# A change to a kernel

A Trainium2 kernel in raw Bass. Each change is traced through the code before it is run; then its result is given, and at the end why.

## The inputs

From the reference program:

~~~python
D_MODEL = 1024
BATCH = 1
SEQ = 1024
DEPTH = 1
D_MIX = D_MODEL
ROPE_THETA = 500000.0
Q_BLOCK = 128
NSA_HEADS = 8
NSA_KV_GROUPS = 2
NSA_HPG = NSA_HEADS // NSA_KV_GROUPS
NSA_HEAD_DIM = 64
NSA_ROPE_DIM = NSA_HEAD_DIM // 4
CMP_BLOCK = 32
CMP_STRIDE = 16
CMP_HIDDEN = 4 * NSA_HEAD_DIM
SLC_BLOCK = 64
SLC_TOPK = 16
WINDOW = 512
FORCE_SCORE = 1e9
MLA_HEADS = 8
MLA_NOPE_DIM = 64
MLA_ROPE_DIM = 32
MLA_V_DIM = 64
MLA_Q_RANK = 384
MLA_KV_RANK = 256
D_FF = 2816
ALPHA = (2.0 * DEPTH) ** 0.25
BETA = (8.0 * DEPTH) ** -0.25
N_MOD = 9
EPS = 1e-5
NSA_Q = NSA_HEADS * NSA_HEAD_DIM
NSA_KV = NSA_KV_GROUPS * NSA_HEAD_DIM
NSA_GATE = 3 * NSA_HEADS
IN_SIZES = [NSA_Q] + [NSA_KV] * 6 + [NSA_GATE, MLA_Q_RANK, MLA_KV_RANK, MLA_ROPE_DIM]
D_IN = sum(IN_SIZES)
kernel_name = "hymba_nsa_mla_macaron_deepnorm_adaln"
_drawn_inputs = setup_inputs
def setup_inputs(seed: int = 0) -> dict:
    key = jax.random.key(seed)
    ks = jax.random.split(key, 24)
    n = lambda k, shape, s: jax.random.normal(k, shape, jnp.float32) * s
    L = DEPTH
    return {
        "x": n(ks[0], (BATCH, SEQ, D_MODEL), 1.0),
        "c": n(ks[1], (BATCH, D_MODEL), 1.0),
        "w_ada": n(ks[2], (L, D_MODEL, N_MOD * D_MODEL), 0.25 * D_MODEL ** -0.5),
        "b_ada": n(ks[3], (L, N_MOD * D_MODEL), 0.01),
        "ln_g": 1.0 + n(ks[4], (L, 3, D_MODEL), 0.02),
        "ln_b": n(ks[5], (L, 3, D_MODEL), 0.02),
        "ffn1_wg": n(ks[6], (L, D_MODEL, D_FF), D_MODEL ** -0.5),
        "ffn1_wu": n(ks[7], (L, D_MODEL, D_FF), D_MODEL ** -0.5),
        "ffn1_wd": n(ks[8], (L, D_FF, D_MODEL), BETA * D_FF ** -0.5),
        "w_in": n(ks[9], (L, D_MODEL, D_IN), D_MODEL ** -0.5),
        "cmp_k_pos": n(ks[10], (L, CMP_BLOCK, NSA_HEAD_DIM), 0.02),
        "cmp_k_w1": n(ks[11], (L, CMP_BLOCK * NSA_HEAD_DIM, CMP_HIDDEN), (CMP_BLOCK * NSA_HEAD_DIM) ** -0.5),
        "cmp_k_w2": n(ks[12], (L, CMP_HIDDEN, NSA_HEAD_DIM), CMP_HIDDEN ** -0.5),
        "cmp_v_pos": n(ks[13], (L, CMP_BLOCK, NSA_HEAD_DIM), 0.02),
        "cmp_v_w1": n(ks[14], (L, CMP_BLOCK * NSA_HEAD_DIM, CMP_HIDDEN), (CMP_BLOCK * NSA_HEAD_DIM) ** -0.5),
        "cmp_v_w2": n(ks[15], (L, CMP_HIDDEN, NSA_HEAD_DIM), CMP_HIDDEN ** -0.5),
        "mla_q_norm": 1.0 + n(ks[16], (L, MLA_Q_RANK), 0.02),
        "mla_kv_norm": 1.0 + n(ks[17], (L, MLA_KV_RANK), 0.02),
        "mla_w_uq": n(ks[18], (L, MLA_Q_RANK, MLA_HEADS * (MLA_NOPE_DIM + MLA_ROPE_DIM)), MLA_Q_RANK ** -0.5),
        "mla_w_ukv": n(ks[19], (L, MLA_KV_RANK, MLA_HEADS * (MLA_NOPE_DIM + MLA_V_DIM)), MLA_KV_RANK ** -0.5),
        "w_out": n(ks[20], (L, D_MIX, D_MODEL), BETA * D_MIX ** -0.5),
        "ffn2_wg": n(ks[21], (L, D_MODEL, D_FF), D_MODEL ** -0.5),
        "ffn2_wu": n(ks[22], (L, D_MODEL, D_FF), D_MODEL ** -0.5),
        "ffn2_wd": n(ks[23], (L, D_FF, D_MODEL), BETA * D_FF ** -0.5),
    }
def setup_inputs(seed=0):
    import zlib
    import numpy as np
    out = dict(_drawn_inputs(seed))
    spreads = {}
    factors = {'b_ada': 7.767,
     'cmp_k_pos': 50.813,
     'cmp_k_w1': 3.713,
     'cmp_k_w2': 3.694,
     'cmp_v_pos': 64.0,
     'mla_q_norm': 8.0,
     'mla_kv_norm': 8.0}
    for name, (base, spread) in spreads.items():
        noise = np.random.default_rng([zlib.crc32(name.encode()), seed]).standard_normal(out[name].shape)
        drawn = base * np.exp(spread * noise) if base else spread * noise
        out[name] = __import__('jax').numpy.asarray(drawn.astype(out[name].dtype))
    for name, factor in factors.items():
        out[name] = (out[name] * factor).astype(out[name].dtype)
    return out
~~~

## The kernel

This version passes the check below. Parts that the changes do not touch are left out, as marked.

~~~python
from contextlib import ExitStack
import concourse.bass as bass
from concourse import mybir
F32 = mybir.dt.float32
F32R = mybir.dt.float32r
ALU = mybir.AluOpType
ACT = mybir.ActivationFunctionType
AX = mybir.AxisListType.X
P = 128
HALF = 512
T = 1024
D = 1024
TT = T // P
DC = D // P
D_FF = 2816
FC = D_FF // P
N_MOD = 9
EARLY = 2
LATE = N_MOD - EARLY
ALPHA = 2.0 ** 0.25
EPS = 1e-5
HD = 64
# ... lines 23 to 33 left out
COL_KR = COL_CKV + KV_RANK
ROPE_N = 16
ROPE_M = 32
D_IN = COL_KR + ROPE_M
LATENTS = ((COL_CQ, Q_RANK), (COL_CKV, KV_RANK))
MD = HD + ROPE_M
COL_QM = HEADS * HD
# ... lines 41 to 52 left out
class Scope:
    finished = []
    def __init__(self, nc, stage, side="left"):
        self.nc, self.stage, self.side, self.stack, self.sems = nc, stage, side, ExitStack(), []
# ... lines 57 to 59 left out
    def __exit__(self, *a):
        Scope.finished += self.sems
        return self.stack.__exit__(*a)
    def sb(self, name, shape, dt=F32):
        return self.stack.enter_context(self.nc.sbuf_tensor(f"{self.stage}_{name}", shape, dt, side=self.side))
    def ps(self, name, shape):
        return self.stack.enter_context(self.nc.psum_tensor(f"{self.stage}_{name}", shape, F32))
    def sem(self, name):
        self.sems.append(self.nc.alloc_semaphore(f"{self.stage}_{name}"))
        return self.sems[-1]
    def block(self):
        return self.stack.enter_context(self.nc.Block())
def constants(nc, ident, ones):
    with Scope(nc, "const") as s:
        filled = s.sem("filled")
        block = s.block()
        @block.gpsimd
        def _(pool):
            pool.memset(ones[:, :], 1.0)
            pool.memset(ident[:, :], 0.0).then_inc(filled, 1)
            pool.wait_ge(filled, 1)
            pool.affine_select(out=ident[:, :], in_=ident[:, :], compare_op=ALU.not_equal, fill=1.0,
                               base=0, pattern=[[-1, P]], channel_multiplier=1)
def column_sums(pe, ones, part, vectors, cols, done):
    for at, n in enumerate(vectors):
        for cc in range(DC):
            last = pe.matmul(cols[:, at, cc:cc + 1], part[:, n, cc * P:(cc + 1) * P], ones[:, 0:1], start=True, stop=True)
    last.then_inc(done, 1)
def row_sums(pe, ones, part, vectors, rows, done):
    for at, n in enumerate(vectors):
        for h in range(2):
# ... lines 91 to 105 stand in the diff
        block = s.block()
        w_src = w_ada[0].rearrange("(p k) n -> p k n", k=DC)
        b_src = b_ada.rearrange("l (v n) -> l v n", n=D)
        @block.sync
        def _(sp):
# ... lines 111 to 129 stand in the diff
            pool.memset(part_late[:, :, :], 0.0).then_inc(zeroed, 1)
        @block.scalar
        def _(act):
            act.wait_ge(c_in, 16)
            act.activation(silu_c[:, :], c_col[:, :], ACT.Silu).then_inc(silu_done, 1)
            act.wait_ge(norm_turned, 1)
            act.activation(norm_cols[:, :, :, :].rearrange("p a n c -> p (a n c)"), norm_ps[:, :], ACT.Copy)
            act.wait_ge(summed, 1)
            act.activation(shift[:, 0, :], cols[:, 0, :], ACT.Identity)
            act.activation(scale[:, 0, :], cols[:, 1, :], ACT.Identity, bias=ones[:, 0:1])
        @block.vector
        def _(dve):
            dve.wait_ge(silu_done, 1)
# ... lines 143 to 153 stand in the diff
        @block.tensor
        def _(pe):
            pe.wait_ge(norm_in, 32)
            pe.transpose(norm_ps[:, :], norm_rows[:, :], ident[0:2 * 3 * DC, 0:2 * 3 * DC]).then_inc(norm_turned, 1)
            pe.wait_ge(w_used, EARLY * DC)
            column_sums(pe, ones, part, (0, 1), cols, summed)
class Turn:
    SLOTS = 4
    def __init__(self, s, banks, units, ident):
        self.banks, self.units, self.ident = banks, units, ident
        self.u = s.sb("u", [P, self.SLOTS, HALF])
        self.tp = s.ps("tp", [P, banks, HALF])
        self.turned, self.placed, self.lo_done = s.sem("turned"), s.sem("placed"), s.sem("lo_done")
        self.hi_act, self.hi_dve = s.sem("hi_act"), s.sem("hi_dve")
        plain = units[0][3] is None
# ... lines 169 to 173 left out
    def pe(self, pe, m):
        if m >= self.banks:
            pe.wait_ge(self.bank_read, m - self.banks + 1)
        for i, tile in enumerate(self.units[m][0]):
            t = pe.transpose(self.bank(m)[:, i * P:(i + 1) * P], tile, self.ident[:, :])
        t.then_inc(self.turned, 1)
    def act(self, act, m):
        tiles, hi, lo, scale, shift = self.units[m]
        u = self.u[:, m % self.SLOTS, :]
        act.wait_ge(self.turned, m + 1)
        if scale is None:
# ... lines 185 to 188 left out
        if shift is None:
            act.activation(u, self.bank(m), ACT.Copy, scale=scale).then_inc(self.placed, 1)
        else:
            act.activation(u, self.bank(m), ACT.Identity, scale=scale, bias=shift).then_inc(self.placed, 1)
# ... lines 193 to 195 left out
    def dve(self, dve, m):
        tiles, hi, lo, scale, shift = self.units[m]
        u = self.bank(m) if scale is None else self.u[:, m % self.SLOTS, :]
        if self.by_act[m]:
            dve.wait_ge(self.hi_act, self.made[m])
        else:
            dve.wait_ge(self.placed, m + 1)
            dve.tensor_copy(hi, u).then_inc(self.hi_dve, 1)
            dve.wait_ge(self.hi_dve, self.made[m])
        dve.tensor_tensor(lo, u, hi.bitcast(F32), ALU.subtract).then_inc(self.lo_done, 1)
def row_units(x, scale, shift, u_hi, u_lo):
    units = []
    for h in range(2):
        for c in range(DC):
            cols = slice(h * HALF, (h + 1) * HALF)
# ... lines 211 to 217 stand in the diff
        @block.sync
        def _(sp):
            ahead(sp)
            if reload is not None:
                for i in range(TT):
                    sp.dma_start(reload[0][:, i, :], reload[1][i * P:(i + 1) * P, :]).then_inc(reload[2], 16)
# ... lines 224 to 229 stand in the diff
            for m in range(len(turn.units)):
                turn.act(act, m)
        @block.vector
        def _(dve):
            for m in range(len(turn.units)):
                turn.dve(dve, m)
class Residual:
    def __init__(self, s, norm_rows):
        self.norm_rows = norm_rows
        self.ticks = s.sem("ticks")
        if norm_rows is not None:
            self.gain, self.offset = s.sb("gain", [P, D]), s.sb("offset", [P, D])
            self.rows_in = s.sem("rows_in")
    def load(self, sp):
        if self.norm_rows is not None:
            for place, rows in zip((self.gain, self.offset), self.norm_rows):
                sp.dma_start(place[:, :], rows.to_broadcast([P, D])).then_inc(self.rows_in, 16)
    def grow(self, dve, x_sb, i):
        x = x_sb[:, i, :]
        if self.norm_rows is None:
# ... lines 250 to 256 left out
    def ends(self, i):
        return i + 1 if self.norm_rows is None else 2 * i + 2
LATE_TILES = DC // 2
class HiddenWeights:
    def __init__(self, s, wg, wu, wd):
        self.raw = {k: s.sb(f"w{k}_raw", [P, DC, P]) for k in "gud"}
        self.landed = {k: s.sem(f"w{k}_landed") for k in "gud"}
        self.src = {k: a[0].rearrange("(c p) n -> p c n", p=P) for k, a in (("g", wg), ("u", wu))}
        self.src["d"] = wd[0].rearrange("(f p) n -> f p n", p=P)
    def load(self, sp, k, f):
        if k == "d":
            at = self.src["d"][bass.ts(f, 1)].rearrange("a p n -> p (a n)")
            sp.dma_start(self.raw["d"][:, :, :].rearrange("p c n -> p (c n)"), at).then_inc(self.landed["d"], 16)
        else:
            sp.dma_start(self.raw[k][:, :, :], self.src[k][:, :, bass.ts(f, P)]).then_inc(self.landed[k], 16)
    def ahead(self, sp):
        for k in "gud":
            self.load(sp, k, 0)
def swiglu(nc, stage, weights, gate_dram, x_sb, u_hi, u_lo, norm_rows=None, late=None):
    with Scope(nc, stage) as s:
        raw, landed = weights.raw, weights.landed
        hi = {k: s.sb(f"w{k}_hi", [P, DC, P], F32R) for k in "gud"}
        lo = {k: s.sb(f"w{k}_lo", [P, DC, P], F32R) for k in "gud"}
        wd_gated = s.sb("wd_gated", [P, D])
        gate = s.sb("gate", [P, D])
# ... lines 282 to 295 left out
        if late is not None:
            w_ada, silu_c, ones, part_late = late
            gate_summed = s.sem("gate_summed")
            ada = s.sb("ada", [P, 2, D])
            ada_in, weighed = [s.sem(f"ada_in{n}") for n in range(2)], s.sem("weighed")
            ada_src = w_ada[0].rearrange("(p k) n -> p k n", k=DC)
            parts = part_late[:, :, :].rearrange("p v n -> p (v n)")
        block = s.block()
# ... lines 304 to 312 left out
        def late_steps(eng, one, rest):
            if late is None:
# ... lines 315 to 320 left out
            if rest is not None:
# ... lines 322 to 331 left out
        def _(sp):
            def load(f):
                for k in "gud":
                    sp.wait_ge(gated if k == "d" else split[k], f)
                    weights.load(sp, k, f)
            if gate_dram is not None:
                sp.dma_start(gate[:, :], gate_dram.to_broadcast([P, D])).then_inc(gate_in, 16)
            residual.load(sp)
            load(1)
            with sp.Fori(2, FC) as f:
                load(f)
        @block.gpsimd
        def _(pool):
            def bring(f, parity):
                if isinstance(f, int):
                    for k in range(DC if f == 0 else 0):
                        if k >= 2:
                            pool.wait_ge(weighed, k - 1)
                        pool.dma_start(ada[:, k % 2, :], ada_src[:, k, EARLY * D:(EARLY + 1) * D]).then_inc(ada_in[k % 2], 16)
                    return
                for j in range(LATE_TILES):
                    pool.wait_ge(weighed, f * LATE_TILES + (j - 1))
                    at = ada_src[:, parity * LATE_TILES + j, bass.ds(EARLY * D + (f - parity) * (D // 2), D)]
                    pool.dma_start(ada[:, j % 2, :], at).then_inc(ada_in[j % 2], 16)
            if late is not None:
                late_steps(pool, bring, None)
        @block.scalar
        def _(act):
# ... lines 360 to 368 left out
            def step(f, parity):
                act.wait_ge(landed["u"], f * 16 + 16)
# ... lines 371 to 377 left out
                if not_last(f):
                    act.wait_ge(landed["g"], f * 16 + 32)
# ... lines 380 to 384 left out
            act.wait_ge(landed["g"], 16)
# ... lines 386 to 393 left out
        def _(dve):
# ... lines 395 to 397 left out
            def gate_down(f):
                dve.wait_ge(landed["d"], f * 16 + 16)
# ... lines 400 to 423 left out
            def weigh_gate():
                for k in range(DC):
# ... lines 426 to 428 left out
                    dve.scalar_tensor_tensor(out=part_late[:, 0, :], in0=ada[:, k % 2, :], scalar=silu_c[:, k:k + 1],
                                             in1=part_late[:, 0, :], op0=ALU.mult, op1=ALU.add).then_inc(weighed, 1)
            def weigh(f, parity, tiles):
                acc = parts[:, bass.ds((f - parity) * (D // 2), D)]
# ... lines 433 to 516 left out
class Normalise:
    def __init__(self, s, x_sb):
        self.x_sb = x_sb
# ... lines 520 to 531 left out
    def statistics(self, dve, i):
        for h in range(2):
            dve.bn_stats(self.stats[:, i, h, :], self.x_sb[:, i, h * HALF:(h + 1) * HALF]).then_inc(self.halved, 1)
# ... lines 535 to 549 left out
    def apply(self, act, i):
# ... lines 551 to 554 left out
        act.activation(x, x, ACT.Identity, scale=self.rstd[:, i:i + 1], bias=self.minus_mean[:, i:i + 1]).then_inc(self.normed, 1)
def norm_turn(nc, stage, x_sb, n, norm_cols, shift, scale, ident, u_hi, u_lo, ahead, late=None):
    with Scope(nc, stage) as s:
# ... lines 558 to 561 left out
        if late is not None:
            ones, part_late, gate_dram, shifts, scales = late
            gate = s.sb("gate", [P, 2, D])
            cols = s.ps("cols", [P, 4, DC])
            rows = s.ps("rows", [P, 2, D])
# ... lines 567 to 569 left out
        block = s.block()
        @block.sync
        def _(sp):
            ahead(sp)
            if late is not None:
                sp.wait_ge(gate_made, 2)
                sp.dma_start(gate_dram.unsqueeze(0), gate[0:1, :, :]).then_inc(gate_out, 16)
                sp.wait_ge(gate_out, 16)
        @block.tensor
        def _(pe):
            if late is not None:
                column_sums(pe, ones, part_late, (1, 2, 4, 5), cols, cols_summed)
            for half in range(2):
                pe.wait_ge(norm.normed, (half + 1) * TT // 2)
                for m in range(half * DC, (half + 1) * DC):
                    turn.pe(pe, m)
                if half == 0 and late is not None:
                    row_sums(pe, ones, part_late, (3, 6), rows, rows_summed)
        @block.scalar
        def _(act):
            norm.root(act, 0)
            for i in range(TT):
                norm.apply(act, i)
                if i == 2 and late is not None:
                    act.wait_ge(cols_summed, 1)
                    for m in range(2):
                        act.activation(shifts[:, m + 1, :], cols[:, 2 * m, :], ACT.Identity).then_inc(cols_out, 1)
                        act.activation(scales[:, m + 1, :], cols[:, 2 * m + 1, :], ACT.Identity, bias=ones[:, 0:1]).then_inc(cols_out, 1)
# ... lines 598 to 601 left out
            for m in range(TT // 2, len(turn.units)):
                turn.act(act, m)
                if m == TT and late is not None:
                    act.wait_ge(rows_summed, 1)
                    for n, part in enumerate((1.0, 0.5)):
                        act.activation(gate[0:1, n, :], rows[0:1, n, :], ACT.Copy, scale=part, bias=part).then_inc(gate_made, 1)
        @block.vector
        def _(dve):
            norm.begin(dve)
            for i in range(TT):
                norm.factor(dve, i)
                if i == 3:
                    if late is not None:
                        dve.wait_ge(cols_out, 4)
                    dve.tensor_tensor(gain[:, :], norm_cols[:, 0, n, :], scale, ALU.mult).then_inc(folded, 1)
                    dve.tensor_tensor(offset[:, :], norm_cols[:, 1, n, :], scale, ALU.mult).then_inc(offset_scaled, 1)
                    dve.wait_ge(offset_scaled, 1)
                    dve.tensor_tensor(offset[:, :], offset[:, :], shift, ALU.add).then_inc(folded, 1)
                if i >= TT // 2 + 1:
                    turn.dve(dve, i - TT // 2 - 1)
            for m in range(TT // 2 - 1, len(turn.units)):
                turn.dve(dve, m)
def norm_out(nc, stage, x_sb, g_dram, b_dram, out_dram):
    with Scope(nc, stage) as s:
# ... lines 626 to 629 left out
        block = s.block()
        @block.sync
        def _(sp):
            sp.dma_start(g_row[:, :], g_dram.to_broadcast([P, D])).then_inc(rows_in, 16)
            sp.dma_start(b_row[:, :], b_dram.to_broadcast([P, D])).then_inc(rows_in, 16)
            for i in range(TT):
                sp.wait_ge(shifted, i + 1)
                sp.dma_start(out_dram[0, i * P:(i + 1) * P, :], x_sb[:, i, :]).then_inc(stored, 16)
            sp.wait_ge(stored, 16 * TT)
        @block.scalar
        def _(act):
            norm.root(act, 0)
            for i in range(TT):
                norm.apply(act, i)
        @block.vector
        def _(dve):
            def scale_tile(i):
                if i == 0:
                    dve.wait_ge(rows_in, 32)
                dve.wait_ge(norm.normed, i + 1)
                dve.tensor_tensor(x_sb[:, i, :], x_sb[:, i, :], g_row[:, :], ALU.mult).then_inc(scaled, 1)
            norm.begin(dve)
            for i in range(TT):
                norm.factor(dve, i)
                if i:
                    scale_tile(i - 1)
            scale_tile(TT - 1)
        @block.gpsimd
        def _(pool):
            pool.wait_ge(rows_in, 32)
            for i in range(TT):
                pool.wait_ge(scaled, i + 1)
                pool.tensor_tensor(x_sb[:, i, :], x_sb[:, i, :], b_row[:, :], ALU.add).then_inc(shifted, 1)
class Chunks:
    SLOTS = 4
    def __init__(self, s, w_dram, width, gate_dram=None):
        self.width, self.gate_dram = width, gate_dram
        self.raw = s.sb("w_raw", [P, self.SLOTS, width])
        self.landed = [s.sem(f"w_landed{k}") for k in range(self.SLOTS)]
# ... lines 669 to 672 left out
    def load(self, sp, n, c):
        k = c % self.SLOTS
        sp.dma_start(self.raw[:, k, :], self.src[:, c, bass.ds(n * self.width, self.width)]).then_inc(self.landed[k], 16)
    def ahead(self, sp):
# ... lines 677 to 680 left out
def project(nc, stage, chunks, blocks, u_hi, u_lo, out, out_in=None, beside=None):
    slots, width, gated_too = chunks.SLOTS, chunks.width, chunks.gate_dram is not None
    raw, landed = chunks.raw, chunks.landed
    with Scope(nc, stage) as s:
        hi = s.sb("w_hi", [P, slots, width], F32R)
        lo = s.sb("w_lo", [P, slots, width], F32R)
        if beside is not None:
            x_sb, norm_rows, x_dram, x_out, table = beside
            residual = Residual(s, norm_rows)
            rope = RopeSparse(s)
        acc = s.ps("acc", [P, TT, HALF])
        gated, hi_ready, split = s.sem("gated"), s.sem("hi_ready"), s.sem("split")
        used, row_done, taken = s.sem("used"), s.sem("row_done"), s.sem("taken")
        block = s.block()
# ... lines 695 to 722 left out
        def _(sp):
            def load(n, first=0):
                for c in range(first, DC):
                    sp.wait_ge(split, n * DC + c - slots + 1)
                    chunks.load(sp, n, c)
            load(0, slots)
            if beside is not None:
                residual.load(sp)
                for i in range(TT):
                    sp.wait_ge(residual.ticks, residual.ends(i))
                    sp.dma_start(x_dram[i * P:(i + 1) * P, :], x_sb[:, i, :]).then_inc(x_out, 16)
            steps(sp, load, True)
            if beside is not None:
                sp.wait_ge(x_out, 16 * TT)
        @block.scalar
        def _(act):
            def make_hi(n, c):
                k = c % slots
                if not gated_too:
                    act.wait_ge(landed[k], (n * 2 + c // slots) * 16 + 16)
# ... lines 743 to 757 left out
        def _(dve):
            def make_lo(n, c):
                k = c % slots
                if gated_too:
                    dve.wait_ge(landed[k], (n * 2 + c // slots) * 16 + 16)
# ... lines 763 to 774 left out
            def take(n):
                if gated_too:
                    if n == 0:
                        dve.wait_ge(*out_in)
                    for i in range(TT):
                        dve.wait_ge(row_done, n * TT + i + 1)
                        at = out[:, i, bass.ds(n * width, width)]
                        dve.tensor_tensor(at, at, acc[:, i, 0:width], ALU.add).then_inc(taken, 1)
# ... lines 783 to 788 left out
        def _(pe):
            def one(n):
                for c in range(DC):
                    pe.wait_ge(split, n * DC + c + 1)
                    for i in range(TT):
                        if c == 0 and later(n, 0):
                            pe.wait_ge(taken, (n - 1) * TT + i + 1)
                        for m, (u, w) in enumerate(((u_hi, hi), (u_hi, lo), (u_lo, hi))):
                            last = pe.matmul(acc[:, i, 0:width], u[:, c, i * P:(i + 1) * P], w[:, c % slots, :],
                                             start=(c == 0 and m == 0), stop=(c == DC - 1 and m == 2))
                        if c == DC - 1:
                            last.then_inc(row_done, 1)
                    if c < DC - 1:
                        last.then_inc(used, 1)
            steps(pe, one)
def rope_rows(eng, at, heads, half, cos, sin, tmp, ticks):
    sem, n = ticks
# ... lines 806 to 823 left out
        half = ROPE_N // 2
# ... lines 825 to 834 left out
        half = ROPE_M // 2
# ... lines 836 to 839 left out
def sparse_inputs(nc, stage, h, table, gates, ident, pos, w1, w2, k_hi, k_lo, v, kc_hi, kc_lo, vc, rstd):
    with Scope(nc, stage) as s:
# ... lines 842 to 859 left out
        w_in, w2_in, pos_in, padded = [s.sem(f"w_in{n}") for n in range(2)], s.sem("w2_in"), s.sem("pos_in"), s.sem("padded")
# ... lines 861 to 864 left out
        block = s.block()
# ... lines 866 to 869 left out
        def _(sp):
            for kv in range(2):
                sp.dma_start(w1_sb[:, kv, :, :], w1[kv][0].rearrange("(a p) n -> p a n", p=P)).then_inc(w_in[kv], 16)
                if kv == 0:
                    with nc.allow_non_contiguous_dma(reason="two small tables of positions, their dimension on partitions"):
                        for n in range(2):
                            sp.dma_start(pos_sb[:, n, :], pos[n][0].rearrange("(a j) d -> (j d) a", j=2)).then_inc(pos_in, 16)
                for twice in range(2):
                    sp.dma_start(w2_sb[:, kv, :, twice * HD:(twice + 1) * HD],
                                 w2[kv][0].rearrange("(m p) d -> p m d", p=P)).then_inc(w2_in, 16)
        @block.tensor
        def _(pe):
# ... lines 882 to 889 left out
            for kv in range(2):
                pe.wait_ge(w_in[kv], 16)
# ... lines 892 to 912 left out
        def _(pool):
            pool.memset(blocks[:, :, :, :, N_CMP:CMP_PAD], 0.0).then_inc(padded, 1)
            for i in range(TT):
                rope.tile(pool, h, table, i)
        @block.scalar
        def _(act):
# ... lines 919 to 930 left out
            for br in range(2):
                for g in range(GROUPS):
                    rows = h[:, :, col_v[br] + g * HD:col_v[br] + (g + 1) * HD]
                    act.activation(v[:, br, g, :, 0:HD], rows, ACT.Copy).then_inc(v_hi_done, 1)
# ... lines 935 to 944 left out
            for n, (col, rank) in enumerate(LATENTS):
                act.activation(root[:, n, :], sums[:, n, :], ACT.Sqrt, scale=1.0 / rank, bias=eps[:, 0:1]).then_inc(rooted, 1)
# ... lines 947 to 955 left out
        def _(dve):
# ... lines 957 to 972 left out
            for n, (br, g) in enumerate((br, g) for br in range(2) for g in range(GROUPS)):
                dve.wait_ge(v_hi_done, n + 1)
                rows = h[:, :, col_v[br] + g * HD:col_v[br] + (g + 1) * HD]
# ... lines 976 to 983 left out
def masks(nc, stage, ident, ident_r, causal, window, compressed):
    with Scope(nc, stage) as s:
        width = 2 * P + TT * CMP_PAD
        m = s.sb("m", [P, width])
        zeroed, cut, copied = s.sem("zeroed"), s.sem("cut"), s.sem("copied")
        block = s.block()
        @block.gpsimd
        def _(pool):
            pool.memset(m[:, :], 0.0).then_inc(zeroed, 1)
            pool.wait_ge(zeroed, 1)
            pool.affine_select(out=m[:, 0:P], in_=m[:, 0:P], compare_op=ALU.is_ge, fill=MASKED, base=0,
                               pattern=[[-1, P]], channel_multiplier=1).then_inc(cut, 1)
            pool.affine_select(out=m[:, P:2 * P], in_=m[:, P:2 * P], compare_op=ALU.is_gt, fill=MASKED, base=0,
                               pattern=[[1, P]], channel_multiplier=-1).then_inc(cut, 1)
            last = m[:, 2 * P:width].rearrange("p (i n) -> p i n", n=CMP_PAD)
            pool.affine_select(out=last, in_=last, compare_op=ALU.is_ge, fill=MASKED, base=1 - CMP_BLOCK,
                               pattern=[[P, TT], [-CMP_STRIDE, CMP_PAD]], channel_multiplier=1).then_inc(cut, 1)
        @block.vector
        def _(dve):
            dve.tensor_copy(ident_r[:, :], ident[:, :])
            dve.wait_ge(cut, 3)
            dve.tensor_copy(causal[:, :], m[:, 0:P])
            dve.tensor_copy(window[:, :], m[:, P:2 * P])
            dve.tensor_copy(compressed[:, :, :], m[:, 2 * P:width].rearrange("p (i n) -> p i n", n=CMP_PAD))
class LatentWeights:
# ... lines 1009 to 1015 left out
    def ahead(self, sp):
# ... lines 1017 to 1019 left out
        with self.nc.allow_non_contiguous_dma(reason="two norms' gains, one column each chunk"):
            for place, row in ((self.gain[:, 0:q_chunks], self.q_norm), (self.gain[:, q_chunks:], self.kv_norm)):
                sp.dma_start(place, row[0].rearrange("(c p) -> p c", p=P)).then_inc(self.gain_in, 16)
def latent_inputs(nc, stage, h, table, ident, weights, q_hi, q_lo, kv_hi, kv_lo, ukv_hi, ukv_lo, v):
    with Scope(nc, stage) as s:
# ... lines 1025 to 1044 left out
        block = s.block()
# ... lines 1046 to 1051 left out
        def _(act):
            for kind, n in order:
                if kind == "w":
                    raw, hi, lo, c, landed = chunks[n]
                    act.wait_ge(landed, 16)
                    act.activation(hi[:, c, :], raw[:, c, :], ACT.Copy).then_inc(hi_ready, 1)
                elif kind == "u":
                    if n == 0:
                        act.wait_ge(weights.gain_in, 32)
                    turn.act(act, n)
                else:
                    act.wait_ge(v_done, n + 1)
                    act.activation(v[:, :, n, 0:HD], v_ps[:, n % 3, :].rearrange("p (h d) -> p h d", d=HD), ACT.Copy).then_inc(v_hi_done, 1)
            for n in range(2 * TT):
                i, e = divmod(n, 2)
                act.wait_ge(q_done, n + 1)
                at = h[:, i, COL_QM + e * half_q:COL_QM + (e + 1) * half_q]
                act.activation(at, q_ps[:, n % 3, 0:half_q], ACT.Copy, scale=MLA_SCALE).then_inc(q_taken, 1)
        @block.vector
        def _(dve):
            for kind, n in order:
                if kind == "w":
                    raw, hi, lo, c, landed = chunks[n]
                    dve.wait_ge(hi_ready, n + 1)
                    dve.tensor_tensor(lo[:, c, :], raw[:, c, :], hi[:, c, :].bitcast(F32), ALU.subtract).then_inc(split, 1)
                elif kind == "u":
                    turn.dve(dve, n)
                else:
                    dve.wait_ge(v_hi_done, n + 1)
                    dve.tensor_tensor(v[:, :, n, HD:2 * HD], v_ps[:, n % 3, :].rearrange("p (h d) -> p h d", d=HD),
                                      v[:, :, n, 0:HD].bitcast(F32), ALU.subtract).then_inc(v_lo_done, 1)
            for i in range(TT):
                dve.wait_ge(q_taken, 2 * (i + 1))
                rope.tile(dve, h, table, i)
        @block.tensor
        def _(pe):
# ... lines 1088 to 1090 left out
            for i in range(TT):
# ... lines 1092 to 1097 left out
                rows = slice(i * P, (i + 1) * P)
# ... lines 1099 to 1131 left out
        self.before = before
# ... lines 1133 to 1137 left out
def attend(nc, stage, units, staging, ident, ident_r, slots, lead, burst, early, ahead=None, beside=None):
# ... lines 1139 to 1161 left out
        for k, block in enumerate(u.blocks):
# ... lines 1163 to 1195 left out
    with Scope(nc, stage) as s:
# ... lines 1197 to 1213 left out
        block = s.block()
        bank_of = lambda step: ring[:, ring_no[step] % RING, :] if step in ring_no else None
        @block.sync
        def _(sp):
            if ahead is not None:
                ahead(sp)
        @block.tensor
        def _(pe):
            for step in steps:
# ... lines 1223 to 1229 left out
                elif kind == "score":
                    m = score_no[step]
                    pe.wait_ge(ring_free, ring_no[[x for x in steps if x[0] == "stage" and x[1] <= n][-1]] + 1)
# ... lines 1233 to 1302 left out
        def _(dve):
            guards = 0
            for step in steps:
# ... lines 1306 to 1311 left out
                elif kind == "score":
# ... lines 1313 to 1315 left out
                    if min(u.widths) == max(u.widths):
                        rows = scores[:, m % 2, 0:u.together * (u.columns(1).start or T)]
                        rows = rows.rearrange("p (r c) -> p r c", r=u.together)[:, :, 0:u.widths[0]]
# ... lines 1319 to 1371 left out
def sparse_attention(nc, stage, h, k_hi, k_lo, v, kc_hi, kc_lo, vc, gates, ident, ident_r, causal, window, compressed,
                     rstd, ahead):
    with Scope(nc, stage) as s:
        q = s.sb("q", [P, 2, HPG, P], F32R)
        class Staging:
            def places(self, t, side):
                for odd in range(2):
                    own, other = slice(odd * HD, (odd + 1) * HD), slice((1 - odd) * HD, (2 - odd) * HD)
                    rows = side[own, 0:2 * P].rearrange("p (a n) -> p a n", a=2)
                    yield rows, q[own, t % 2, odd::2, :], q[other, t % 2, odd::2, :]
            def pe(self, pe, t, side):
                g, i = divmod(t, TT)
                for pair in range(2):
                    col = COL_Q + (g * HPG + 2 * pair) * HD
                    last = pe.transpose(side[:, pair * P:(pair + 1) * P], h[:, i, col:col + P], ident[:, :])
                return last
            def act(self, act, t, side):
                for rows, hi, lo in self.places(t, side):
                    last = act.activation(hi, rows, ACT.Copy, scale=NSA_SCALE)
                return last
            def dve(self, dve, t, side):
                for rows, hi, lo in self.places(t, side):
                    last = dve.scalar_tensor_tensor(out=lo, in0=rows, scalar=NSA_SCALE, in1=hi.bitcast(F32),
# ... lines 1395 to 1425 left out
        attend(nc, stage + "a", units, Staging(), ident, ident_r, 3, lead=4 * T, burst=1, early=1, ahead=ahead,
               beside=scale_latents)
def latent_attention(nc, stage, h, kv_hi, kv_lo, ukv_hi, ukv_lo, v, ident, ident_r, causal):
    with Scope(nc, stage) as s:
# ... lines 1430 to 1433 left out
        class Staging:
            def pe(self, pe, what, side):
# ... lines 1436 to 1442 left out
                for r in range(4):
                    if what[0] == "q":
                        _, head, half = what
                        rows = h[:, 4 * half + r, COL_QM + head * MD:COL_QM + (head + 1) * MD]
                    else:
                        rows = h[:, 4 * what[1] + r, COL_KR - HD:COL_KR + ROPE_M]
                    last = pe.transpose(side[0:MD, r * P:(r + 1) * P], rows, ident[:, :])
                return last
            def places(self, what, side):
# ... lines 1452 to 1454 left out
                cols = slice(what[-1] * HALF, (what[-1] + 1) * HALF)
# ... lines 1456 to 1459 left out
            def act(self, act, what, side):
                for rows, hi, lo in self.places(what, side):
                    last = act.activation(hi, rows, ACT.Copy)
                return last
            def dve(self, dve, what, side):
                for rows, hi, lo in self.places(what, side):
                    last = dve.tensor_tensor(lo, rows, hi.bitcast(F32), ALU.subtract)
                return last
        def unit(head, half):
            blocks = list(range(4 * half + 4))
            b = head % 2
            col = COL_QM + head * HD
            out = h[:, 4 * half:4 * half + 4, col:col + HD]
            def key_of(r, c0, w):
                rows = slice(r * P, (r + 1) * P)
                hi, lo = q_hi[0:MD, half, rows], q_lo[0:MD, half, rows]
                return [(hi, k_hi[0:MD, b, c0:c0 + w]), (hi, k_lo[0:MD, b, c0:c0 + w]), (lo, k_hi[0:MD, b, c0:c0 + w])]
            before = [("k", head, half), ("q", head, half)]
            if head == 0:
                before = [("r", half)] + before
            widths = [(4 * half + r + 1) * P for r in range(4)]
            return Unit(blocks, P, lambda j: max(0, j - 4 * half), key_of, widths,
# ... lines 1482 to 1496 stand in the diff
    Scope.finished = []
def layer(nc, x, c, w_ada, b_ada, ln_g, ln_b, ffn1_wg, ffn1_wu, ffn1_wd, w_in, cmp_k_pos, cmp_k_w1, cmp_k_w2,
          cmp_v_pos, cmp_v_w1, cmp_v_w2, mla_q_norm, mla_kv_norm, mla_w_uq, mla_w_ukv, w_out, ffn2_wg, ffn2_wu,
          ffn2_wd, rope_table, out):
    Scope.finished = []
    gate_dram = nc.dram_tensor("gate_rows", [2, D], F32, kind="Internal").ap()
    x_dram = nc.dram_tensor("x_rows", [T, D], F32, kind="Internal").ap()
    norm_rows = lambda n: (ln_g[0, n:n + 1, :], ln_b[0, n:n + 1, :])
    with Scope(nc, "all") as a:
        ident = a.sb("ident", [P, P])
        ones = a.sb("ones", [P, P])
        ident_r = a.sb("ident_r", [P, P], F32R)
        causal = a.sb("causal", [P, P], F32R)
        window = a.sb("window", [P, P], F32R)
        compressed = a.sb("compressed", [P, TT, CMP_PAD], F32R)
        table = a.sb("table", [P, TT, ROPE_N + ROPE_M])
        gates = a.sb("gates", [P, TT, N_GATE])
        shift = a.sb("shift", [P, 3, DC])
# ... lines 1515 to 1537 stand in the diff
                              chunks.ahead, late=(ones, part_late, gate_dram, shift, scale))
                h = h_alive.enter_context(Scope(nc, "h")).sb("h", [P, TT, D_IN])
                project(nc, "in", chunks, 4, u_hi, u_lo, h, beside=(x_sb, norm_rows(0), x_dram, x_out, table))
            clear_semaphores(nc)
            latent_in = Scope(nc, "latent_w", side="right")
            latent_in.__enter__()
            latent_weights = LatentWeights(nc, latent_in, mla_w_uq, mla_w_ukv, mla_q_norm, mla_kv_norm)
            with Scope(nc, "sparse") as b:
                k_hi = b.sb("k_hi", [P, 2, GROUPS, T], F32R)
                k_lo = b.sb("k_lo", [P, 2, GROUPS, T], F32R)
                v = b.sb("v", [P, 2, GROUPS, TT, P], F32R)
                kc_hi = b.sb("kc_hi", [P, GROUPS, CMP_PAD], F32R)
                kc_lo = b.sb("kc_lo", [P, GROUPS, CMP_PAD], F32R)
                vc = b.sb("vc", [P, GROUPS, P], F32R)
                rstd = b.sb("rstd", [P, 2, TT])
                sparse_inputs(nc, "sparse_in", h, table, gates, ident, (cmp_k_pos, cmp_v_pos), (cmp_k_w1, cmp_v_w1),
                              (cmp_k_w2, cmp_v_w2), k_hi, k_lo, v, kc_hi, kc_lo, vc, rstd)
                sparse_attention(nc, "nsa", h, k_hi, k_lo, v, kc_hi, kc_lo, vc, gates, ident, ident_r, causal, window,
                                 compressed, rstd, latent_weights.ahead)
            with Scope(nc, "latent") as b:
# ... lines 1558 to 1562 left out
                with Scope(nc, "queries") as t:
                    q_hi = t.sb("q_hi", [P, 3, T], F32R)
                    q_lo = t.sb("q_lo", [P, 3, T], F32R)
                    latent_inputs(nc, "latent_in", h, table, ident, latent_weights, q_hi, q_lo, kv_hi, kv_lo, ukv_hi,
                                  ukv_lo, v)
                latent_in.__exit__(None, None, None)
                latent_attention(nc, "mla", h, kv_hi, kv_lo, ukv_hi, ukv_lo, v, ident, ident_r, causal)
            clear_semaphores(nc)
            r = Scope(nc, "mix_out", side="right")
            r.__enter__()
            x_sb = r.sb("x", [P, TT, D])
            u_hi = r.sb("u_hi", [P, DC, T], F32R)
            u_lo = r.sb("u_lo", [P, DC, T], F32R)
            x_back = r.sem("x_back")
            chunks_in = Scope(nc, "w_out", side="right")
            chunks_in.__enter__()
            chunks = Chunks(chunks_in, w_out[0], HALF, gate_dram[0:1, :])
            modulated_transpose(nc, "turn3", h, None, None, ident, u_hi, u_lo, chunks.ahead, (x_sb, x_dram, x_back))
        project(nc, "out", chunks, 2, u_hi, u_lo, x_sb, (x_back, 16 * TT))
        chunks_in.__exit__(None, None, None)
        with Scope(nc, "ffn2") as w:
            weights = HiddenWeights(w, ffn2_wg, ffn2_wu, ffn2_wd)
            norm_turn(nc, "norm2", x_sb, 1, norm_cols, shift[:, 2, :], scale[:, 2, :], ident, u_hi, u_lo, weights.ahead)
            swiglu(nc, "glu2", weights, gate_dram[1:2, :], x_sb, u_hi, u_lo, norm_rows(1))
        norm_out(nc, "norm3", x_sb, *norm_rows(2), out)
        r.__exit__(None, None, None)
INPUTS = ("x", "c", "w_ada", "b_ada", "ln_g", "ln_b", "ffn1_wg", "ffn1_wu", "ffn1_wd", "w_in", "cmp_k_pos", "cmp_k_w1",
# ... lines 1590 to 1595 left out
        half = width // 2
# ... lines 1597 to 1600 left out
def kernel(**inputs):
# ... lines 1602 to 1608 left out
    out = nc.dram_tensor("out_x", (1, T, D), F32, kind="ExternalOutput").ap()
# ... lines 1610 to 1612 left out
~~~

## The check

Each version is built for the chip and then run in the instruction-level simulator with its race detector on. The run must end, and the outputs must be finite and agree with the reference within bounds. A version can fail by a data race, a semaphore race, a deadlock, NaN or inf, wrong values, a read of memory that it has not written, or a refusal by the build. The simulator fills memory that was never written with NaN and refuses most reads of bytes that still belong to an earlier tile.

## Change 1, to the kernel above

~~~diff
--- before.py
+++ after.py
@@ -91,15 +91,17 @@
             last = pe.matmul(rows[0:1, at, h * HALF:(h + 1) * HALF], ones[:, 0:1],
                              part[:, n, h * HALF:(h + 1) * HALF], start=True, stop=True)
     last.then_inc(done, 1)
-def modulation(nc, c, w_ada, b_ada, ln_g, ln_b, x, ident, ones, x_sb, silu_c, part_late, norm_cols, shift, scale):
+def modulation(nc, c, w_ada, b_ada, ln_g, ln_b, x, ident, ones, x_sb, silu_c, part_late, norm_cols, shift, scale,
+               rope_table, table, x_in):
     with Scope(nc, "mod") as s:
         c_col = s.sb("c_col", [P, DC])
-        w = s.sb("w", [P, DC, D])
+        w = s.sb("w", [P, EARLY, DC, D])
         part = s.sb("part", [P, EARLY, D])
         norm_rows = s.sb("norm_rows", [2 * 3 * DC, P])
         cols = s.ps("cols", [P, 2, DC])
         norm_ps = s.ps("norm_ps", [P, 2 * 3 * DC])
-        x_in, c_in, b_in, w_in = s.sem("x_in"), s.sem("c_in"), s.sem("b_in"), [s.sem(f"w_in{k}") for k in range(DC)]
+        c_in, b_in, table_in = s.sem("c_in"), s.sem("b_in"), s.sem("table_in")
+        w_in = [[s.sem(f"w_in{v}_{k}") for k in range(DC)] for v in range(EARLY)]
         zeroed, silu_done, w_used = s.sem("zeroed"), s.sem("silu_done"), s.sem("w_used")
         summed = s.sem("summed")
         norm_in, norm_turned = s.sem("norm_in"), s.sem("norm_turned")
@@ -111,19 +113,18 @@
             sp.dma_start(c_col[:, :], c.rearrange("b (p k) -> (b p) k", k=DC)).then_inc(c_in, 16)
             for n, rows_dram in enumerate((ln_g, ln_b)):
                 sp.dma_start(norm_rows[n * 3 * DC:(n + 1) * 3 * DC, :], rows_dram[0].rearrange("n (c p) -> (n c) p", p=P)).then_inc(norm_in, 16)
-            def load(v):
+            for v in range(EARLY):
                 for k in range(DC):
-                    if v:
-                        sp.wait_ge(w_used, (v - 1) * DC + k + 1)
-                    sp.dma_start(w[:, k, :], w_src[:, k, v * D:(v + 1) * D]).then_inc(w_in[k], 16)
-            load(0)
-            sp.wait_ge(zeroed, 1)
-            sp.dma_start(part[0:1, :, :], b_src[:, 0:EARLY, :]).then_inc(b_in, 16)
-            sp.dma_start(part_late[0:1, :, :], b_src[:, EARLY:N_MOD, :]).then_inc(b_in, 16)
-            for v in range(1, EARLY):
-                load(v)
-            sp.dma_start(x_sb[:, :, :], x[0].rearrange("(i p) d -> p i d", p=P)).then_inc(x_in, 16)
-            sp.wait_ge(x_in, 16)
+                    sp.dma_start(w[:, v, k, :], w_src[:, k, v * D:(v + 1) * D]).then_inc(w_in[v][k], 16)
+                    if v == 0 and k == 2:
+                        sp.wait_ge(zeroed, 1)
+                        sp.dma_start(part[0:1, :, :], b_src[:, 0:EARLY, :]).then_inc(b_in, 16)
+                        sp.dma_start(part_late[0:1, :, :], b_src[:, EARLY:N_MOD, :]).then_inc(b_in, 16)
+            sp.dma_start(table[:, :, :], rope_table.rearrange("(i p) d -> p i d", p=P)).then_inc(table_in, 16)
+            for half in range(2):
+                tiles = slice(half * TT // 2, (half + 1) * TT // 2)
+                sp.dma_start(x_sb[:, tiles, :], x[0].rearrange("(i p) d -> p i d", p=P)[:, tiles, :]).then_inc(x_in[half], 16)
+            sp.wait_ge(table_in, 16)
         @block.gpsimd
         def _(pool):
             pool.memset(part[:, :, :], 0.0)
@@ -143,11 +144,11 @@
             dve.wait_ge(b_in, 32)
             def weigh(v):
                 for k in range(DC):
-                    dve.wait_ge(w_in[k], v * 16 + 16)
+                    dve.wait_ge(w_in[v][k], 16)
                     if v or k:
                         dve.wait_ge(w_used, v * DC + k)
                     acc = part[:, v, :]
-                    dve.scalar_tensor_tensor(out=acc, in0=w[:, k, :], scalar=silu_c[:, k:k + 1], in1=acc,
+                    dve.scalar_tensor_tensor(out=acc, in0=w[:, v, k, :], scalar=silu_c[:, k:k + 1], in1=acc,
                                              op0=ALU.mult, op1=ALU.add).then_inc(w_used, 1)
             for v in range(EARLY):
                 weigh(v)
@@ -211,7 +212,7 @@
             units.append(([x[:, 4 * h + i, c * P:(c + 1) * P] for i in range(4)], u_hi[:, c, cols], u_lo[:, c, cols],
                           None if scale is None else scale[:, c:c + 1], None if scale is None else shift[:, c:c + 1]))
     return units
-def modulated_transpose(nc, stage, x_sb, shift, scale, ident, u_hi, u_lo, ahead, reload=None):
+def modulated_transpose(nc, stage, x_sb, shift, scale, ident, u_hi, u_lo, ahead, reload=None, arrives=None):
     with Scope(nc, stage) as s:
         turn = Turn(s, 6, row_units(x_sb, scale, shift, u_hi, u_lo), ident)
         block = s.block()
@@ -224,6 +225,8 @@
         @block.tensor
         def _(pe):
             for m in range(len(turn.units)):
+                if arrives is not None and m % DC == 0:
+                    pe.wait_ge(arrives[m // DC], 16)
                 turn.pe(pe, m)
         @block.scalar
         def _(act):
@@ -1482,15 +1485,6 @@
                         lambda r: [((4 * half + r) * P, causal[:, :])], lambda j: v[:, head, j, :], out, False, None, before)
         units = [unit(head, half) for head in range(HEADS) for half in range(2)]
         attend(nc, stage + "a", units, Staging(), ident, ident_r, 2, lead=4 * T, burst=9, early=1)
-def load_rows(nc, stage, pairs):
-    with Scope(nc, stage) as s:
-        landed = s.sem("landed")
-        block = s.block()
-        @block.sync
-        def _(sp):
-            for place, rows in pairs:
-                sp.dma_start(place, rows.rearrange("(i p) d -> p i d", p=P)).then_inc(landed, 16)
-            sp.wait_ge(landed, 16 * len(pairs))
 def clear_semaphores(nc):
     nc.clear_and_free_semaphores(Scope.finished)
     nc.all_engine_barrier()
@@ -1515,23 +1509,22 @@
         scale = a.sb("scale", [P, 3, DC])
         silu_c = a.sb("silu_c", [P, DC])
         norm_cols = a.sb("norm_cols", [P, 2, 3, DC])
-        x_out = a.sem("x_out")
+        x_in, x_out = [a.sem(f"x_in{half}") for half in range(2)], a.sem("x_out")
         constants(nc, ident, ones)
         masks(nc, "masks", ident, ident_r, causal, window, compressed)
-        load_rows(nc, "tables", [(table[:, :, :], rope_table)])
         with ExitStack() as h_alive:
             with Scope(nc, "mix_in", side="right") as r:
                 x_sb = r.sb("x", [P, TT, D])
                 with Scope(nc, "late") as t:
                     part_late = t.sb("part_late", [P, LATE, D])
                     modulation(nc, c, w_ada, b_ada, ln_g, ln_b, x, ident, ones, x_sb, silu_c, part_late, norm_cols, shift,
-                               scale)
+                               scale, rope_table, table, x_in)
                     u_hi = r.sb("u_hi", [P, DC, T], F32R)
                     u_lo = r.sb("u_lo", [P, DC, T], F32R)
                     with Scope(nc, "ffn1") as w:
                         weights = HiddenWeights(w, ffn1_wg, ffn1_wu, ffn1_wd)
                         modulated_transpose(nc, "turn1", x_sb, shift[:, 0, :], scale[:, 0, :], ident, u_hi, u_lo,
-                                            weights.ahead)
+                                            weights.ahead, arrives=x_in)
                         swiglu(nc, "glu1", weights, None, x_sb, u_hi, u_lo, late=(w_ada, silu_c, ones, part_late))
                     chunks = Chunks(r, w_in[0], D_IN // 4)
                     norm_turn(nc, "norm1", x_sb, 0, norm_cols, shift[:, 1, :], scale[:, 1, :], ident, u_hi, u_lo,
~~~

### Trace

1. The hunks in the diff's order.
 - `modulation` signature and buffers: takes `rope_table, table, x_in`. `w` becomes `[P, EARLY, DC, D]`, `w_in` becomes a 2 by 8 list, `table_in` is new, and the local `x_in` goes.
 - Sync block: all 16 weight loads go out without waits on `w_used`. The `zeroed` wait and the bias loads sit after k = 2 of v = 0. Then come the table, x in two halves, and a final wait on `table_in` alone.
 - Vector: waits `w_in[v][k]` at 16 and reads `w[:, v, k, :]`.
 - `modulated_transpose`: new `arrives`, with a PE wait on it at `m % DC == 0`.
 - `load_rows` and its call are removed.
 - `layer`: `x_in` is made as two semaphores in scope "all", passed to `modulation` and to turn1.

2. Space. `w` goes from 8·1024·4 = 32768 bytes to 65536 bytes a partition. Alive with it: `x_sb` 32768, `part_late` 7·1024·4 = 28672, `part` 8192, `norm_rows` 512, `c_col` 32. The long-lived tiles are `ident`, `ones`, `ident_r`, `causal`, `window` at 512 each, `table` 8·48·4 = 1536, and `compressed`, `gates` and column tiles of a few KiB. The sum is near 140 KiB, against about 208 KiB usable by the Trainium skill's SBUF page. `u_hi` and `u_lo` are made only after `modulation` returns. Space holds by a wide margin.

3. Semaphore count. Added: 8 in `w_in`, `table_in`, and one more `x_in`. Removed: `landed`. The net is +9 before the first `clear_semaphores`. The printed scopes up to there (const 1, masks 3, mod about 25, turn1 5, weights 3, glu1, norm1, chunks 4, in) come to roughly a hundred, with some lists left out, against the 256 on the core, of which some are reserved. Names are distinct: `mod_w_in0_0` through `mod_w_in1_7`, `all_x_in0`, `all_x_in1`.

4. Weight loads. First trip: v = 0, k = 0 writes `w[:, 0, 0, :]` and raises `w_in[0][0]` to 16. Middle: v = 0, k = 7. Last: v = 1, k = 7 writes `w[:, 1, 7, :]` and raises `w_in[1][7]`. Is the removed `w_used` wait still needed? It guarded the rewriting of slot k by v = 1; each (v, k) now has its own 4096 bytes, so nothing is rewritten. Every semaphore gets exactly one DMA, hence a wait at 16 means that load has fully landed. No two transfers share a count.

5. Vector chain. `w_used` rises once per step; at v = 0, k = 1 the wait is 1, at v = 1, k = 0 it is 8, at v = 1, k = 7 it is 15. Each accumulate reads `part[:, v, :]` after the previous one has completed. PE waits `EARLY * DC` = 16, the full total. The values agree.

6. Bias rows. `sp.wait_ge(zeroed, 1)` comes after three weight loads. Could it block for ever? `zeroed` is raised by pool's second memset, which waits for nothing in the visible lines, so it is always met. Does it cover `part`, whose memset carries no increment? Each Q7 core takes instructions in order, and the second instruction completes only when all eight cores are done, so the first memset is finished as well. `b_in` reaches 32 with both rows, and vector waits 32 before reading `part`. `part_late[0:1]` is complete by that same wait, before swiglu's DVE updates it.

7. Table. Formerly loaded by `load_rows` in its own block; the `landed` wait went with it. Now `table_in` reaches 16 from one DMA and sync waits for it before leaving the block. The source rearranges `[1024, 48]` to `[128, 8, 48]`, which matches `table`. Its printed readers are `project` "in", `sparse_inputs` and `latent_inputs`, all in later blocks. Neither `constants` nor `masks`, the only earlier blocks, is given `table`.

8. x halves. half 0: `slice(0, 4)`; half 1: `slice(4, 8)`. Destination and source are both `[128, 4, 1024]`. `x_in[0]` and `x_in[1]` get 16 each. The block can end with these transfers in flight. Question: can anything touch `x_sb` before they land? The next block that touches it is turn1. There the scale is given, so the scalar and vector engines read PSUM banks and `u`; only `pe.transpose` reads `x_sb`.

9. PE waits in turn1. Units are built h outer, c inner, so m = 0..7 read tiles 0..3 and m = 8..15 read tiles 4..7. At m = 0, `arrives[0]` is waited at 16; at m = 5, none is needed; at m = 8, `arrives[1]` at 16; m = 15 is covered by it. The index m // DC is 0 or 1, within the list. The added wait precedes `turn.pe`, whose bank wait for m = 8 is `bank_read` >= 3, fed by earlier units. The DMAs depend on nothing in turn1, so no cycle exists.

10. swiglu's vector engine then reads and rewrites `x_sb` without waiting on `x_in`. PE observed both semaphores in turn1, and the boundary between blocks orders PE's work before glu1's; the vector engine is thereby behind the DMAs too. The old code relied on the same boundary to carry sync's `x_in` wait over to PE, so a block end does join the engines. That settles the transitive order.

11. In-flight x against reused memory. On leaving "mod", `w`, `part`, `c_col` and `norm_rows` are freed. `c_in`, `norm_in`, `b_in` and all `w_in` were waited for by some engine, so no transfer to the freed bytes remains. The x transfers write `x_sb`, which sits in scope `r` and lives on; `u_hi` and `u_lo` are stacked beside it and the ffn1 weights go on the other side.

12. Clearing. `Scope.finished` takes semaphores at scope exit. `x_in` belongs to `a`, still open at the `clear_semaphores` calls printed inside `layer`, so no clear strikes a live wait. turn1 runs once; turn3 passes `reload` and leaves `arrives` at None, so the 16s are not reused. No printed caller of `load_rows` remains.

13. Forecast. The riskiest new access is the read of `x_sb` by the transposes while the x loads span a block boundary; `pe.wait_ge(arrives[m // DC], 16)` covers it for both halves, and later engines inherit it at the block end. No fault was found in the weight, bias, table or semaphore changes. The version is expected to pass.

Verdict before the run: it passes the check (chance of passing: 93 in 100).

### Result

The version passed the check.

## Why change 1 passed

A near version failed with a semaphore race:

~~~text
SemaphoreRace: SP (I-121) increments semaphore 109:mod_w_in0 from 16 to 32 and is not ordered after DVE (I-151)'s wait for it >= 16, which can be met by SP (I-110) (incremented it to 16) and also by this update: on hardware the wait may pass after either.
~~~

From that version to this one:

~~~diff
--- before.py
+++ after.py
@@ -101,5 +101,6 @@
         cols = s.ps("cols", [P, 2, DC])
         norm_ps = s.ps("norm_ps", [P, 2 * 3 * DC])
-        c_in, b_in, table_in, w_in = s.sem("c_in"), s.sem("b_in"), s.sem("table_in"), [s.sem(f"w_in{k}") for k in range(DC)]
+        c_in, b_in, table_in = s.sem("c_in"), s.sem("b_in"), s.sem("table_in")
+        w_in = [[s.sem(f"w_in{v}_{k}") for k in range(DC)] for v in range(EARLY)]
         zeroed, silu_done, w_used = s.sem("zeroed"), s.sem("silu_done"), s.sem("w_used")
         summed = s.sem("summed")
@@ -115,5 +116,5 @@
             for v in range(EARLY):
                 for k in range(DC):
-                    sp.dma_start(w[:, v, k, :], w_src[:, k, v * D:(v + 1) * D]).then_inc(w_in[k], 16)
+                    sp.dma_start(w[:, v, k, :], w_src[:, k, v * D:(v + 1) * D]).then_inc(w_in[v][k], 16)
                     if v == 0 and k == 2:
                         sp.wait_ge(zeroed, 1)
@@ -123,5 +124,5 @@
             for half in range(2):
                 tiles = slice(half * TT // 2, (half + 1) * TT // 2)
-                sp.dma_start(x_sb[:, tiles, :], x[0].rearrange("(i p) d -> p i d", p=P)[:, tiles, :]).then_inc(x_in, 16)
+                sp.dma_start(x_sb[:, tiles, :], x[0].rearrange("(i p) d -> p i d", p=P)[:, tiles, :]).then_inc(x_in[half], 16)
             sp.wait_ge(table_in, 16)
         @block.gpsimd
@@ -144,5 +145,5 @@
             def weigh(v):
                 for k in range(DC):
-                    dve.wait_ge(w_in[k], v * 16 + 16)
+                    dve.wait_ge(w_in[v][k], 16)
                     if v or k:
                         dve.wait_ge(w_used, v * DC + k)
@@ -226,5 +227,5 @@
             for m in range(len(turn.units)):
                 if arrives is not None and m % DC == 0:
-                    pe.wait_ge(arrives, 16 * (m // DC + 1))
+                    pe.wait_ge(arrives[m // DC], 16)
                 turn.pe(pe, m)
         @block.scalar
@@ -1509,5 +1510,5 @@
         silu_c = a.sb("silu_c", [P, DC])
         norm_cols = a.sb("norm_cols", [P, 2, 3, DC])
-        x_in, x_out = a.sem("x_in"), a.sem("x_out")
+        x_in, x_out = [a.sem(f"x_in{half}") for half in range(2)], a.sem("x_out")
         constants(nc, ident, ones)
         masks(nc, "masks", ident, ident_r, causal, window, compressed)
~~~

The version holds because each weight load has its own semaphore. The passing kernel used one `w_in[k]` for both values of `v`. It was protected by `sp.wait_ge(w_used, (v - 1) * DC + k + 1)`, which issued the second load only after the vector engine had passed its first wait and used the tile.

The change removes that wait. The doubled `w` removes the overwriting of data, but not the sharing of a count. The near version kept the shared `w_in[k]`, so its first load of `v = 1` (I-121) could raise `mod_w_in0` from 16 to 32 with nothing placing it after the vector wait for 16 (I-151), or after the increment of I-110, which is meant to meet that wait. Either order would have made it safe; the message names the missing order after the wait. The Trainium skill's DMA page adds that two DMAs in flight on one semaphore can fill each other's count before either has landed.

`sp.dma_start(w[:, v, k, :], w_src[:, k, v * D:(v + 1) * D]).then_inc(w_in[v][k], 16)` with `dve.wait_ge(w_in[v][k], 16)` leaves each wait one possible source. `x_in[half]` and `pe.wait_ge(arrives[m // DC], 16)` do the same for the two x loads. That a shared `x_in` would fail alone is likely, not run.

On a chip. No chip run of this version is shown, and a pass in the simulator leaves that open.

The trace in hindsight. The forecast was right. Step 4 decided it: each (v, k) has its own 4096 bytes and its own semaphore, with one DMA raising it to 16. It closes both duties of the removed `w_used` wait. Steps 8 and 9 do the same for x, with tiles 0..3 and 4..7 and waits at m = 0 and m = 8.

Step 13 ranks the x read as riskiest; the near run failed at the weight semaphores, which step 4 had closed. The sums in steps 2 and 3 and the `bank_read` feed in step 9 rest partly on left-out lines. Step 10's block-end ordering is inferred from the old code. The pass settles those doubts for the check: space, semaphore count and x in flight across the block end.

To carry over. When a buffer is doubled and the wait before its reload is dropped, check the completion semaphore as well as the bytes. If two loads can be in flight and a wait targets the first one's count, give each its own semaphore, or issue the second only in an order after that wait or after the first one's increment.
